# A change to a kernel

A Trainium2 kernel in raw Bass. Each change is traced through the code before it is run; then its result is given, and at the end why.

## The inputs

From the reference program:

~~~python
D_MODEL = 1024
BATCH = 1
SEQ = 256
DEPTH = 2
MEM_LEN = 256
EPS = 1e-6
D_FF = 2816
CONV_WIDTH = 3
CONV_CH = D_MODEL // 2
SWA_HEADS = 8
SWA_KV_HEADS = 2
SWA_HEAD_DIM = 64
WINDOW = 128
MOBA_HEADS = 8
MOBA_KV_HEADS = 4
MOBA_HEAD_DIM = D_MODEL // MOBA_HEADS
MOBA_BLOCK = 256
MOBA_TOPK = 3
MOBA_Q_CHUNK = 16
REL_BUCKETS = 32
REL_MAX_DIST = 128
REL_HEADS = SWA_HEADS
XA_HEADS = 4
XA_HEAD_DIM = 128
XA_W = XA_HEADS * XA_HEAD_DIM
N_EVEN = (DEPTH + 1) // 2
N_ODD = DEPTH // 2
SWA_Q_W = SWA_HEADS * SWA_HEAD_DIM
SWA_KV_W = SWA_KV_HEADS * SWA_HEAD_DIM
EVEN_IN = 3 * CONV_CH + SWA_Q_W + 2 * SWA_KV_W
EVEN_MIX = CONV_CH + SWA_Q_W
MOBA_Q_W = MOBA_HEADS * MOBA_HEAD_DIM
MOBA_KV_W = MOBA_KV_HEADS * MOBA_HEAD_DIM
ODD_IN = MOBA_Q_W + 2 * MOBA_KV_W
DEPTH_2 = 1
CHUNK = 64
D_PLE = 256
D_CONV = 512
CONV_WIDTH_2 = 31
N_HEADS_GLA = 4
D_GLA_K = 256
D_GLA_V = 512
HEAD_K = D_GLA_K // N_HEADS_GLA
HEAD_V = D_GLA_V // N_HEADS_GLA
GATE_RANK = 16
GATE_TAU = 16.0
def setup_inputs(seed=0):
    out = dict(first_inputs(seed))
    for name, value in second_inputs(seed + 1).items():
        if name != "x":
            out[name + "_2"] = value
    return out
def setup_inputs(seed=0):
    import zlib
    import numpy as np
    out = dict(_drawn_inputs(seed))
    spreads = {}
    factors = {'ffn1_norm': 3.516,
     'ev_sinks': 4.247,
     'xa_norm': 8.0,
     'mem_norm': 8.0,
     'ffn2_norm': 5.214,
     'conv_b_2': 3.878,
     'conv_ln_g_2': 3.096,
     'conv_ln_b_2': 8.0,
     'gate_b_2': 3.905,
     'gla_norm_2': 3.432,
     'ffn2_norm_2': 3.567,
     'ple_norm_2': 7.155}
    for name, (base, spread) in spreads.items():
        noise = np.random.default_rng([zlib.crc32(name.encode()), seed]).standard_normal(out[name].shape)
        drawn = base * np.exp(spread * noise) if base else spread * noise
        out[name] = __import__('jax').numpy.asarray(drawn.astype(out[name].dtype))
    for name, factor in factors.items():
        out[name] = (out[name] * factor).astype(out[name].dtype)
    return out
~~~

## The kernel

This version passes the check below. Parts that the changes do not touch are left out, as marked.

~~~python
from contextlib import ExitStack
import numpy as np
import concourse.bass as bass
from concourse import mybir
P = 128
T = 256
NT = T // P
D = 1024
KD = D // P
FF = 2816
# ... lines 11 to 19 stand in the diff
NAT_BEFORE_2 = 7 + 4 + 2 + 4
ACC_BEFORE_PLE = 3 * 11
ROOT_SCALE = 0.5 * 0.375 ** 3
RAW = 3
SPL = 6
LEAD = SPL - 1
# ... lines 26 to 61 left out
    def next(self, name, n=1):
        self.seen[name] += n
        self.eng.wait_ge(self.sems[name], self.seen[name])
    def skip(self, name, n):
        self.seen[name] += n
def build(nc, a, out):
# ... lines 68 to 131 left out
    for u, (kind, _) in enumerate(units):
        in_slot[u % RAW] += 32 if kind == PAIRED else 16
        landed.append(in_slot[u % RAW])
    with ExitStack() as ctx:
# ... lines 136 to 140 left out
        x = sb("x", [P, NT, D])
        xT = sb("xT", [P, KD, 2, T], F32R)
        xT_hi, xT_lo = xT[:, :, 0, :], xT[:, :, 1, :]
        yT_hi = sb("yT_hi", [P, KD, T], F32R)
        yT_lo = sb("yT_lo", [P, KD, T], F32R)
# ... lines 146 to 155 left out
        diag = sb("diag", [P, NT, P])
        scale_row = sb("scale_row", [P, T])
# ... lines 158 to 162 left out
        bank = ctx.enter_context(nc.psum_tensor("bank", [P, 8, 512], F32))
# ... lines 164 to 176 left out
        mem_in = arena[:, 8192:10240].rearrange("p (t d) -> p t d", t=NT)
        junk = arena[:, 0:1024]
        result = arena[:, 0:2048].rearrange("p (t d) -> p t d", t=NT)
        prob = arena[:, 0:3072].rearrange("p (g c) -> p g c", c=512)
        probT = arena[:, 3072:6144].rearrange("p (g c) -> p g c", c=512)
# ... lines 182 to 185 left out
        q_sb = arena[:, 6144:8192].rearrange("p (h t) -> p h t", t=T)
        k_sb = arena[:, 8192:9216].rearrange("p (h t) -> p h t", t=T)
        v_sb = arena[:, 9216:10240].rearrange("p (t d) -> p t d", t=NT)
        mem_k = arena[:, 10240:11264].rearrange("p (h t) -> p h t", t=T)
        mem_v = arena[:, 11264:12288].rearrange("p (t d) -> p t d", t=NT)
        col_rows = arena[:, 2176:2432].rearrange("p (a c) -> p a c", a=2)
        swa_k, swa_v = k_sb[:, 0, :], arena[:, 9216:9472].rearrange("p (t d) -> p t d", t=NT)
# ... lines 193 to 203 left out
        g_v = arena[:, 4224:5248].rearrange("p (t d) -> p t d", t=NT)
        g_r = arena[:, 5248:6272].rearrange("p (t d) -> p t d", t=NT)
# ... lines 206 to 218 left out
        o_nat = arena[:, 9344:10368].rearrange("p (t d) -> p t d", t=NT)
        p_in = arena[:, 6144:6656].rearrange("p (t c) -> p t c", t=NT)
        squares = arena[:, 7168:9216].rearrange("p (t d) -> p t d", t=NT)
        ple_gate = arena[:, 9216:11264].rearrange("p (t d) -> p t d", t=NT)
        def tap_diag(tile, j):
            hi, lo = (memT_hi, memT_lo) if tile == 2 else (yT_hi, yT_lo)
# ... lines 225 to 228 left out
        names = """vectors_loaded first_gains_loaded first_gains_psum x_loaded x1_loaded first_part_loaded second_part_loaded first_hi_ready first_lo_ready mem_loaded table_loaded sinks_loaded gain_loaded rank_loaded
# ... lines 230 to 232 left out
            hi_ready lo_ready half_done
            residual mean_sq mem_normed diag_ready scale_psum scale_ready scaled xT_psum xT_hi_ready xT_lo_ready acc_ready
            gate_part_ready up_part_ready gate_summed up_summed gate_scaled up_scaled act_gate_ready hidden_ready hidden_hi_ready hidden_lo_ready
            q_ready proj_sb nat_sb scores max_ready exp_ready probs_ready probT_psum probT_even probT_odd
            out_psum y_hi_ready y_lo_ready conv_v_ready conv_ready conv_tap dve_step act_step
            rank_psum decays gla_operands gla_scores score_ready kv_psum states_ready ln_ready
            k_nat_psum k_nat_ready glu_ready conv_psum conv_evac o_square gated mean_psum var_in var_psum gate_ready gate_added with_gain final_sq_ready final_rstd_ready act_result dve_result""".split()
        sem = {n: ctx.enter_context(nc.semaphore(n)) for n in names}
        raw_ready = [ctx.enter_context(nc.semaphore(f"raw_ready{i}")) for i in range(RAW)]
        block = ctx.enter_context(nc.Block())
        def d_bank(t, n):
            return bank[:, 4 + 2 * t + n, :]
        def y_bank(t, half):
            return t if half else 4 + t
        def raw_half(v):
            kind = units[v // 2][0]
            slot = raw[:, (v // 2) % RAW, :]
            hi, lo = w_hi[:, v % SPL, :], w_lo[:, v % SPL, :]
            if kind == ROWS:
                return slot[:, (v % 2) * HALF:(v % 2 + 1) * HALF], hi, lo
            if kind == COLS:
                src = slot.rearrange("p (k f) -> p k f", k=KD)[:, :, (v % 2) * P:(v % 2 + 1) * P]
                return src, *(m.rearrange("p (k f) -> p k f", k=KD) for m in (hi, lo))
# ... lines 256 to 265 left out
        def _(sp):
            def load(u, src, i=None):
                slot = u % RAW
                if u >= RAW:
                    ready = 2 * (u - RAW) + 2
                    sp.wait_ge(sem["lo_ready"], ready if i is None else ready + LOOP_HALVES * i)
# ... lines 272 to 297 left out
            while u < len(units):
                if done < len(ffns) and u == ffns[done][0]:
                    _, gate, up, down = ffns[done]
# ... lines 301 to 336 left out
        def _(pool):
# ... lines 338 to 364 left out
            pool.wait_ge(sem["scale_ready"], 2)
            for n, m in enumerate((conv_c[:, 0, :], conv_u, conv_c[:, 1, :], conv_u, conv_b[:, 0, :], conv_b[:, 1, :])):
                pool.wait_ge(sem["nat_sb"], (1, 2, 4, 5, 6, 7)[n])
                m = m.rearrange("p (s t) -> p s t", s=2)
                pool.tensor_tensor(m, m, scale_row[:, None, :].to_broadcast([P, 2, T]), ALU.mult)\
# ... lines 370 to 372 left out
            pool.wait_ge(sem["half_done"], 2 * ffns[3][0])
# ... lines 374 to 388 left out
            for tile in range(DVE_TILES, 4):
                hi, lo = (memT_hi, memT_lo) if tile == 2 else (yT_hi, yT_lo)
# ... lines 391 to 396 left out
            pool.wait_ge(sem["scale_ready"], 8)
            for n in range(2):
                pool.wait_ge(sem["nat_sb"], NAT_BEFORE_2 + 1 + 2 * n)
                m = glu[:, 2 * n:2 * n + 2, PAD:PAD + T]
                pool.tensor_tensor(m, m, scale_row[:, None, :].to_broadcast([P, 2, T]), ALU.mult)\
# ... lines 402 to 404 left out
        def _(act):
            c = Counter(act, sem)
            v_next = [0]
            def split(i=None, v=None):
                v = v_next[0] if v is None else v
                if v >= n_half:
                    return
                slot = (v // 2) % RAW
                if v % 2 == 0:
                    need = landed[v // 2]
                    act.wait_ge(raw_ready[slot], need if i is None else need + 16 * LOOP_HALVES // 2 // RAW * i)
                if v >= SPL:
                    need = v - SPL + 1
                    act.wait_ge(sem["half_done"], need if i is None else need + LOOP_HALVES * i)
                src, hi, _ = raw_half(v)
                act.activation(hi, src, ACT.Copy).then_inc(sem["hi_ready"], 1)
                if i is None:
                    v_next[0] += 1
            def splits(n):
                for _ in range(n):
                    split()
# ... lines 426 to 433 left out
            def xT_his(gain, hi, by_bank=False, ks=range(KD)):
                for k in ks:
# ... lines 436 to 442 left out
                    last = act.activation(hi[:, k, :], src, ACT.Copy, scale=gain_of(gain, k))
                    if not by_bank or k % 2:
                        last.then_inc(sem["xT_hi_ready"], 1)
            def norm(gain):
# ... lines 447 to 452 left out
                split()
            def ffn_step(f, j, i=None, after_sums=None, after_hidden=None):
                g_half = f.v0 + (4 + 6 * (j - 1) if j else 0)
                plus = (lambda k, n: k if i is None else k + n * i)
# ... lines 457 to 459 left out
                def gate_low():
                    act.wait_ge(sem["half_done"], plus(g_half + 2, LOOP_HALVES))
                    act.activation(gate_part[:, :, :], bank[:, 0:2, T:2 * T], ACT.Copy).then_inc(sem["gate_part_ready"], 1)
                def up_low():
                    act.wait_ge(sem["half_done"], plus(g_half + 4, LOOP_HALVES))
                    act.activation(up_part[:, :, :], bank[:, 2:4, T:2 * T], ACT.Copy).then_inc(sem["up_part_ready"], 1)
# ... lines 466 to 468 left out
                for n in range(2):
                    split(i, base + n)
                gate_low()
                split(i, base + 2)
                if j == 0:
                    up_low()
                    if after_sums is not None:
                        after_sums()
                    silu()
                else:
                    silu()
                    split(i, base + 3)
                    up_low()
                if j == NJ - 1:
                    split(i, base + 4)
                act.wait_ge(sem["hidden_ready"], plus(f.j0 + j + 1, 2))
                act.activation(hid_hi[:, 2 * jb:2 * jb + 2, :], hidden[:, jb, :].rearrange("p (s t) -> p s t", s=2),
                               ACT.Copy).then_inc(sem["hidden_hi_ready"], 1)
                if after_hidden is not None:
                    after_hidden()
                for n in range(5 if j == NJ - 1 else 4 if j else 3, n_splits):
                    split(i, base + n)
                if i is None:
                    v_next[0] = base + n_splits
            def memory_squares():
                act.wait_ge(sem["mem_loaded"], 16)
                for t in range(NT):
                    mean_square(t, mem_in, mem_sq)
            class Ffn:
                pass
            n_ffn = [0]
            def ffn(after_sums=None):
# ... lines 501 to 505 left out
                if n_ffn[0] == 6:
                    y_hi(1, lambda n: (yT_hi[:, 0:2, :], halves(bank[:, 5, :])))
# ... lines 508 to 518 left out
            def evac(n, dst, b, func=ACT.Copy, src=None):
                act.wait_ge(sem["half_done"], n)
                src = bank[:, b, :] if src is None else src
                act.activation(dst, src, func).then_inc(sem["nat_sb"], 1)
            def evac_nat(n, dst, b, func=ACT.Copy):
                act.wait_ge(sem["half_done"], n)
                for t in range(NT):
                    last = act.activation(dst[:, t, :], halves(bank[:, b, :])[:, t, :], func, scale=rstd[:, t:t + 1])
                last.then_inc(sem["nat_sb"], 1)
            def halves(m):
                return m.rearrange("p (s t) -> p s t", s=2)
            def evac_q(n, b):
                act.wait_ge(sem["half_done"], n)
                act.activation(q_sb[:, 2 * b:2 * b + 2, :], halves(bank[:, b, :]), ACT.Copy).then_inc(sem["q_ready"], 1)
            def softmax_exp(groups, sinks, from_psum=False):
                for g, (t, heads, nk) in enumerate(groups):
                    c.next("max_ready")
                    for n in range(len(heads)):
                        m = 4 * g + n
                        dst = prob[:, g, n * nk:(n + 1) * nk]
                        src = bank[:, XA_BANK + g, n * nk:(n + 1) * nk] if from_psum else dst
# ... lines 540 to 542 left out
                    if sinks:
                        nh = len(heads)
                        last = act.activation(sink_e[:, 4 * g:4 * g + nh], sink_in[:, 4 * g:4 * g + nh], ACT.Exp)
                    last.then_inc(sem["exp_ready"], 1)
                    yield g
            def probT_copies(groups, which):
# ... lines 549 to 555 stand in the diff
                    c.next("out_psum")
                    d, s = dst(n)
                    act.activation(d, s, ACT.Copy).then_inc(sem["y_hi_ready"], 1)
            for name, n, at in VECTORS[0:2]:
                act.dma_start(col_rows[at:at + n, 0, :], rows_of_vector(a[name])).then_inc(sem["first_gains_loaded"], 16)
            with nc.allow_non_contiguous_dma(reason="32 x 8 table"):
                act.dma_start(table[:, :], a["rel_bias"].rearrange("b h -> h b")).then_inc(sem["table_loaded"], 16)
            def first_split(v, ks, name):
                src, hi, _ = raw_half(v)
                act.activation(hi[:, ks, :], src[:, ks, :], ACT.Copy).then_inc(sem[name], 1)
# ... lines 566 to 589 left out
            v = v_next[0] - LEAD
            splits(3)
            evac_q(v + 2, 0)
            splits(2)
            evac_q(v + 4, 1)
            splits(2)
# ... lines 596 to 625 stand in the diff
                act.activation(yT_hi[:, 2 * n:2 * n + 2, :], halves(conv_y[:, n, :]), ACT.Copy).then_inc(sem["y_hi_ready"], 1)
            splits(6)
            def cross(l):
                norm(COL_OF["xa"] + KD * l)
                v = v_next[0] - LEAD
                splits(3)
# ... lines 632 to 639 left out
                for _ in softmax_exp(XA_GROUPS, False, from_psum=True):
                    pass
# ... lines 642 to 646 left out
                y_hi(2, lambda n: (yT_hi[:, 2 * n:2 * n + 2, :], halves(bank[:, XA_BANK + n, :])))
# ... lines 648 to 660 left out
            soft = softmax_exp(MOBA_GROUPS, False)
            for n in range(2):
                next(soft)
                evac_nat(v + 14 + 2 * n, v_sb[:, :, n * T:(n + 1) * T], 6 + n)
                splits(2)
            next(soft)
            evac(v + 18, mem_k[:, 0:2, :], 6, src=halves(bank[:, 6, :]))
            splits(2)
            next(soft)
            evac(v + 20, mem_k[:, 2:4, :], 7, src=halves(bank[:, 7, :]))
            for _ in soft:
                pass
            probT_copies(MOBA_GROUPS, 0)
            y_hi(4, lambda n: (yT_hi[:, 4 * (n // 2):4 * (n // 2) + 4, (n % 2) * P:(n % 2 + 1) * P],
                               bank[:, y_bank(n % 2, n // 2), :].rearrange("p (i q) -> p i q", i=4)))
# ... lines 676 to 679 left out
            def second_squares():
                for t in range(NT):
# ... lines 682 to 705 left out
            for n in range(2):
                evac(v + 8 + 4 * n, glu[:, 2 * n:2 * n + 2, PAD:PAD + T], 1 + 2 * n, src=halves(bank[:, 1 + 2 * n, :]))
                splits(2)
                act.wait_ge(sem["proj_sb"], PROJ_BEFORE_2 + 4 + n)
                m = sig_b[:, 2 * n:2 * n + 2, :]
                act.activation(m, m, ACT.Sigmoid).then_inc(sem["nat_sb"], 1)
# ... lines 712 to 719 left out
            act.activation(k_nat, bank[:, 4, :], ACT.Copy).then_inc(sem["k_nat_ready"], 1)
# ... lines 721 to 730 left out
            y_hi(2, lambda n: (yT_hi[:, 4 + 2 * n:6 + 2 * n, :], halves(bank[:, 2 + n, :])))
# ... lines 732 to 734 left out
            for pair in (slice(0, 2), slice(2, 4)):
                c.next("ln_ready")
                for n in range(pair.start, pair.stop):
# ... lines 738 to 742 left out
                act.activation(yT_hi[:, pair, :], conv_acc[:, pair, :], ACT.Copy).then_inc(sem["y_hi_ready"], 1)
# ... lines 744 to 764 left out
            act.activation(result[:, 0, :], result[:, 0, :], ACT.Copy, scale=final_rstd[:, 0:1])\
                .then_inc(sem["act_result"], 1)
            act.wait_ge(sem["half_done"], n_half)
# ... lines 768 to 773 left out
            act.activation(result[:, 1, 0:512], result[:, 1, 0:512], ACT.Copy, scale=final_rstd[:, 1:2])\
# ... lines 775 to 778 left out
        def _(dve):
# ... lines 780 to 784 left out
            def split(i=None, v=None):
                v = v_next[0] if v is None else v
                if v >= n_half:
                    return
                dve.wait_ge(sem["hi_ready"], v + 1 if i is None else v + 1 + LOOP_HALVES * i)
                src, hi, lo = raw_half(v)
                dve.tensor_tensor(lo, src, hi.bitcast(F32), ALU.subtract).then_inc(sem["lo_ready"], 1)
                if i is None:
                    v_next[0] += 1
            def splits(n):
                for _ in range(n):
                    split()
# ... lines 797 to 826 left out
            def norm(gain, scale, n_done, q_factor=None):
                xT_los(gain, xT_hi, xT_lo, ks=range(4))
                dve.wait_ge(sem["half_done"], n_done)
# ... lines 830 to 839 left out
            def first_norm():
                dve.wait_ge(sem["gain_loaded"], 16)
                for t in range(NT):
# ... lines 843 to 851 left out
            def scale_copy(b):
                c.next("scale_psum")
                link(dve.tensor_copy(scale_row[:, :], bank[:, b, 0:T]), "scale_ready")
            def scaled(n, dst, b):
                dve.wait_ge(sem["half_done"], n)
                dve.tensor_tensor(dst, halves(bank[:, b, :]), scale_row[:, None, :].to_broadcast([P, 2, T]), ALU.mult)\
                    .then_inc(sem["proj_sb"], 1)
            def residual_part(t, n, scale):
                part = x[:, t, n * 512:(n + 1) * 512]
                dve.scalar_tensor_tensor(part, d_bank(t, n), scale, part, ALU.mult, ALU.add)\
                    .then_inc(sem["residual"], 1)
            def add_residual(scale, between=None):
                for t, n in ((0, 0), (0, 1), (1, 0)):
                    c.next("acc_ready")
                    residual_part(t, n, scale)
                    if between is not None and (t, n) == (0, 0):
                        between()
            def ffn_step(f, j, i=None, after_hidden=None, late=False):
                g_half = f.v0 + (4 + 6 * (j - 1) if j else 0)
                plus = (lambda k, n: k if i is None else k + n * i)
# ... lines 872 to 874 left out
                both = scale_row[:, None, :].to_broadcast([P, 2, T])
# ... lines 876 to 888 left out
                if j == 0:
                    split(i, base)
# ... lines 891 to 894 left out
                    split(i, base + 1)
                    split(i, base + 2)
# ... lines 897 to 901 left out
                else:
                    for n in range(2):
                        split(i, base + n)
                    gate_sum()
                    split(i, base + 2)
                    gate_scale()
                    split(i, base + 3)
# ... lines 909 to 914 left out
                if j == NJ - 1:
                    split(i, base + 4)
# ... lines 917 to 920 left out
                if after_hidden is not None:
                    after_hidden()
                if j == NJ - 1:
                    split(i, base + 5)
                    add_residual(0.5, between=lambda: split(i, base + 6))
                else:
                    for n in range(4 if j else 3, n_splits):
                        split(i, base + n)
                if i is None:
                    v_next[0] = base + n_splits
            class Ffn:
                pass
            n_ffn = [0]
            def ffn(late=False):
# ... lines 935 to 938 left out
                if n_ffn[0] == 6:
                    y_lo(1, lambda n: (yT_lo[:, 0:2, :], halves(bank[:, 5, :]), yT_hi[:, 0:2, :]))
# ... lines 941 to 953 left out
            def logits(groups, sinks, biased):
                for g, (t, heads, nk) in enumerate(groups):
                    c.next("scores")
                    nh = len(heads)
                    m = slice(4 * g, 4 * g + nh)
                    if biased:
                        dst = prob[:, g, :].rearrange("p (h k) -> p h k", k=nk)
                        link(dve.scalar_tensor_tensor(dst, bank[:, g, :].rearrange("p (h k) -> p h k", k=nk),
                                                      q_scale[:, t:t + 1],
                                                      bias[:, heads[0]:heads[0] + nh, T - nk:T], ALU.mult, ALU.add))
                        link(dve.tensor_reduce(top[:, m], dst, AX.X, ALU.max))
                    else:
                        link(dve.tensor_reduce(top[:, m], bank[:, XA_BANK + g, :].rearrange("p (h k) -> p h k", k=nk),
                                               AX.X, ALU.max))
                    if sinks:
                        link(dve.scalar_tensor_tensor(neg_max[:, m], top[:, m], -1.0,
                                                      neg_sink[:, heads[0]:heads[0] + nh], ALU.mult, ALU.min))
                        dve.tensor_tensor(sink_in[:, m], sink[:, heads[0]:heads[0] + nh], neg_max[:, m], ALU.add)\
# ... lines 972 to 978 left out
            def normalise(groups, sinks):
                for g, (t, heads, nk) in enumerate(groups):
                    c.next("exp_ready")
                    nh = len(heads)
# ... lines 983 to 986 left out
                    for n in range(nh):
                        p = prob[:, g, n * nk:(n + 1) * nk]
                        last = dve.tensor_scalar(p, p, inv[:, 4 * g + n:4 * g + n + 1], None, ALU.mult)
                    last.then_inc(sem["probs_ready"], 1)
                    yield g
            def probT_copies(groups, which):
# ... lines 993 to 999 stand in the diff
                    lo, src, hi = dst(n)
                    dve.tensor_tensor(lo, src, hi.bitcast(F32), ALU.subtract).then_inc(sem["y_lo_ready"], 1)
            def memory_scale():
                c.next("mean_sq", 2)
                rsqrt(mem_rstd, mem_sq, small[:, 4:6], small[:, 6:8])
                for t in range(NT):
# ... lines 1006 to 1043 left out
            split()
# ... lines 1045 to 1050 left out
            def conv_taps(n):
                y = halves(conv_y[:, n, :])
                w = COL_OF["conv_w"]
                for i in range(2):
                    ch = 2 * n + i
                    link(dve.tensor_scalar(y[:, i, :], conv_v[:, i, 0:T], cols[:, w + ch:w + ch + 1], None, ALU.mult))
                    for j in (1, 2):
# ... lines 1058 to 1088 stand in the diff
                dve.wait_ge(sem["scaled"], 5 + n)
                dve.tensor_tensor(conv_y[:, n, :], conv_y[:, n, :], conv_b[:, n, :], ALU.mult)\
                    .then_inc(sem["conv_ready"], 1)
            split()
            y_lo(2, lambda n: (yT_lo[:, 2 * n:2 * n + 2, :], halves(conv_y[:, n, :]), yT_hi[:, 2 * n:2 * n + 2, :]))
            v = v_next[0] - LEAD
# ... lines 1095 to 1097 left out
            def cross(l, end):
                norm(COL_OF["xa"] + KD * l, scale=1.0, n_done=end, q_factor=128.0 ** -0.5)
                splits(6 if l == 0 else 2)
                for _ in logits(XA_GROUPS, False, False):
                    pass
                splits(2)
                for _ in normalise(XA_GROUPS, False):
                    pass
                splits(3)
                probT_copies(XA_GROUPS, 1)
                y_lo(2, lambda n: (yT_lo[:, 2 * n:2 * n + 2, :], halves(bank[:, XA_BANK + n, :]),
                                   yT_hi[:, 2 * n:2 * n + 2, :]))
# ... lines 1110 to 1130 left out
            soft = logits(MOBA_GROUPS, False, True)
            norms = normalise(MOBA_GROUPS, False)
            next(soft)
            next(soft)
            splits(2)
            next(soft)
            next(norms)
            splits(2)
            next(soft)
            next(norms)
            splits(2)
            next(soft)
            next(norms)
            next(soft)
            splits(2)
            for _ in norms:
                pass
            probT_copies(MOBA_GROUPS, 1)
            y_lo(4, lambda n: (yT_lo[:, 4 * (n // 2):4 * (n // 2) + 4, (n % 2) * P:(n % 2 + 1) * P],
                               bank[:, y_bank(n % 2, n // 2), :].rearrange("p (i q) -> p i q", i=4),
                               yT_hi[:, 4 * (n // 2):4 * (n // 2) + 4, (n % 2) * P:(n % 2 + 1) * P]))
# ... lines 1152 to 1163 left out
            split()
            scale_copy(7)
            dve.wait_ge(sem["half_done"], v + 2)
            dve.tensor_tensor(rank_x[:, :], bank[:, 0, 0:T], scale_row[:, :], ALU.mult).then_inc(sem["proj_sb"], 1)
            split()
# ... lines 1169 to 1189 left out
            dve.wait_ge(sem["proj_sb"], P1 + 3)
# ... lines 1191 to 1201 left out
            for n in range(2):
                dve.wait_ge(sem["nat_sb"], NAT_BEFORE_2 + 2 + 2 * n)
# ... lines 1204 to 1219 left out
            for n in range(8):
                taps(1 + 3 * n, 4 + 3 * n)
                split()
# ... lines 1223 to 1243 left out
            dve.wait_ge(sem["nat_sb"], NAT_BEFORE_2 + 8)
            link(dve.tensor_tensor(g_r[:, :, :], g_r[:, :, :], gla_gain[:, None, :].to_broadcast([P, NT, 512]), ALU.mult))
            c.next("o_square", 2)
            for h in range(2):
                link(dve.tensor_reduce(o_ms[:, 4 * h:4 * h + 4], score[:, h, :].rearrange("p (n t) -> p n t", n=4),
                                       AX.X, ALU.add))
# ... lines 1250 to 1258 left out
            y_lo(2, lambda n: (yT_lo[:, 4 + 2 * n:6 + 2 * n, :], halves(bank[:, 2 + n, :]), yT_hi[:, 4 + 2 * n:6 + 2 * n, :]))
# ... lines 1260 to 1268 left out
            for pair in pairs:
                dve.tensor_tensor(centred[:, pair, :], centred[:, pair, :], ln_rstd[:, None, :].to_broadcast([P, 2, T]),
                                  ALU.mult).then_inc(sem["ln_ready"], 1)
            split()
            y_lo(2, lambda n: (yT_lo[:, pairs[n], :], conv_acc[:, pairs[n], :], yT_hi[:, pairs[n], :]))
# ... lines 1274 to 1281 left out
            dve.wait_ge(sem["half_done"], n_half - 4)
            def gated(t, c0, c1, part):
                gate = ple_gate[:, t, c0:c1]
                dve.wait_ge(sem["gate_ready"], part + 1)
                link(dve.tensor_tensor(gate, gate, d_bank(t, c0 // 512)[:, c0 % 512:c0 % 512 + c1 - c0], ALU.mult))
# ... lines 1287 to 1325 left out
        def _(pe):
            c = Counter(pe, sem)
            v_next = [0]
            def split_ready(v, i):
                pe.wait_ge(sem["lo_ready"], v + 1 if i is None else v + 1 + LOOP_HALVES * i)
# ... lines 1331 to 1339 left out
            X, Y, MEM, HID = (xT_hi, xT_lo), (yT_hi, yT_lo), (memT_hi, memT_lo), (hid_hi, hid_lo)
            def opening(vs, product, before_last=None):
# ... lines 1342 to 1349 left out
                for n in range(len(vs)):
                    if n == len(vs) - 1 and before_last is not None:
# ... lines 1352 to 1356 left out
                    last.then_inc(sem["half_done"], 1)
            def two_units(before_last=None):
                vs = [take() for _ in range(4)]
                opening(vs, lambda n, k: products(bank[:, n // 2, (n % 2) * T:(n % 2 + 1) * T], w_cols(vs[n], k),
                                                  xk(X, k), n % 2 == 0 and k == 0, k == KD - 1, shared=True), before_last)
            def transposed(v, dst, xs, i=None):
                split_ready(v, i)
                for k in range(KD):
                    last = products(dst, w_cols(v, k), xk(xs, k), k == 0, k == KD - 1)
                last.then_inc(sem["half_done"], 1)
# ... lines 1367 to 1374 left out
            def wide(v, b, i):
# ... lines 1376 to 1378 left out
                last.then_inc(sem["half_done"], 1)
            def natural(v, dst, xs):
                split_ready(v, None)
                for t in range(NT):
                    for k in range(KD):
                        last = products(dst[:, t, :], tuple(m[:, k, t * P:(t + 1) * P] for m in xs), w_cols(v, k),
                                        k == 0, k == KD - 1)
                last.then_inc(sem["half_done"], 1)
            def take():
                v_next[0] += 1
                return v_next[0] - 1
            def col_unit(b, xs):
                for f in range(2):
                    transposed(take(), bank[:, b, f * T:(f + 1) * T], xs)
            def nat_unit(b, xs):
                v = take()
                split_ready(take(), None)
                slot = v % SPL
                for t in range(NT):
                    for k in range(KD):
                        last = products(bank[:, b, t * UC:(t + 1) * UC], tuple(m[:, k, t * P:(t + 1) * P] for m in xs),
# ... lines 1400 to 1408 stand in the diff
                last.then_inc(sem["half_done"], 1)
            def x_transposes(t, ks):
                for k in ks:
                    last = pe.transpose(bank[:, k, t * P:(t + 1) * P], x[:, t, k * P:(k + 1) * P], ident[:, :])
                    if t == 1:
# ... lines 1414 to 1418 left out
            def last_rows(v, ys, tile):
                split_ready(v + 1, None)
                def group(t, n, ss):
                    for s in ss:
                        last = products(d_bank(t, n), tuple(m[:, tile + s, t * P:(t + 1) * P] for m in ys),
                                        w_cols(v + s, n, 512), False, s == 1)
                        if t == 1 and n == 1:
                            last.then_inc(sem["half_done"], 1)
# ... lines 1427 to 1440 left out
            def row_units(n_tiles, ys):
                for tile in range(n_tiles - 2):
                    row_half(take(), d_bank, ys, tile, tile == 0, False)
                last_rows(take(), ys, n_tiles - 2)
                take()
# ... lines 1446 to 1450 left out
            def ffn(late=False, first_up=None, loaded=False):
# ... lines 1452 to 1454 left out
                def gate_up(j, i=None):
                    v = v0 + 4 + 6 * (j - 1)
                    for n in range(4):
                        if j == 1 and n == (3 if late else 1):
                            scale_broadcast(4)
                        if j == 3 and i is None and n in (0, 2):
                            c.next("xT_lo_ready", 2)
                        if n in (0, 2):
                            ready = j0 + j
                            pe.wait_ge(sem["up_summed" if n else "gate_summed"], ready if i is None else ready + 2 * i)
                        wide(v + n, n, i)
                def down(j, v, i=None, between=None):
                    ready = j0 + j + 1
                    pe.wait_ge(sem["hidden_lo_ready"], ready if i is None else ready + 2 * i)
# ... lines 1469 to 1471 left out
                    for s in range(2):
                        row_half(v + s, d_bank, HID, 2 * (j % 2) + s, j == 0 and s == 0, False, i)
                        if s == 0 and between is not None:
                            between()
                if loaded:
                    for pair in ((0, 1), (2, 3)):
                        for n in pair:
# ... lines 1479 to 1483 left out
                            if n == 0:
                                pe.wait_ge(sem["x1_loaded"], 16)
                                for t in range(NT):
                                    x_transposes(t, range(4, KD))
                        for n in pair:
# ... lines 1489 to 1493 left out
                            last.then_inc(sem["half_done"], 1)
# ... lines 1495 to 1498 left out
                if first_up is not None:
                    first_up()
                gate_up(1)
                if first_up is not None:
                    c.next("y_lo_ready")
# ... lines 1504 to 1514 left out
                down(NJ - 1, v0 + FFN_HALVES - 2)
                v_next[0] = v0 + FFN_HALVES
            def score_groups(groups, q_of, k_of, which=None, b0=0):
                for g in range(len(groups)) if which is None else which:
                    t, heads, nk = groups[g]
# ... lines 1520 to 1530 stand in the diff
                for g, (t, heads, nk) in enumerate(groups):
                    c.next("probT_odd" if g % 2 else "probT_even")
                    for n, h in enumerate(heads):
                        for kb in range(nk // P):
                            blk = n * (nk // P) + kb
                            last = pe.matmul(out_of(h, t), v_of(h, kb), probT[:, g, blk * P:(blk + 1) * P],
                                             start=kb == 0, stop=kb == nk // P - 1)
                        if (t, h) in last_of:
                            last.then_inc(sem["out_psum"], 1)
# ... lines 1540 to 1548 left out
            def memory():
# ... lines 1550 to 1552 left out
                for k in range(KD):
                    for t in range(NT):
# ... lines 1555 to 1558 left out
            def transpose_p():
                pe.wait_ge(sem["p_loaded"], 16)
                for k in range(2):
                    for t in range(NT):
                        last = pe.transpose(bank[:, 5, k * T + t * P:k * T + (t + 1) * P],
                                            p_in[:, t, k * P:(k + 1) * P], ident[:, :])
                last.then_inc(sem["out_psum"], 1)
# ... lines 1566 to 1570 left out
            pe.wait_ge(sem["x_loaded"], 16)
            for k in range(4):
                for t in range(NT):
                    x_transposes(t, (k,))
            ffn(loaded=True)
            two_units()
# ... lines 1577 to 1605 stand in the diff
            last_rows(take(), Y, 2)
            take()
            def cross(l):
                two_units()
# ... lines 1610 to 1623 stand in the diff
                       ((1, 1), (1, 3)))
                c.next("y_lo_ready")
                for tile in (0, 1):
                    row_half(take(), d_bank, Y, tile, tile == 0, False)
                c.next("y_lo_ready")
                last_rows(take(), Y, 2)
                take()
# ... lines 1631 to 1634 left out
            col_unit(2, X)
            scale_broadcast(7)
            for b in (3, 4, 5):
                col_unit(b, X)
            for which in ((0, 1, 2), (3, 4, 5)):
                c.next("q_ready", 3 if which[0] == 0 else 1)
                c.next("proj_sb")
                score_groups(MOBA_GROUPS, lambda h, t: q_sb[:, h, t * P:(t + 1) * P],
                             lambda h, nk: k_sb[:, h // 2, 0:nk], which)
            for b in (6, 7):
                nat_unit(b, X)
# ... lines 1646 to 1655 stand in the diff
            c.next("y_lo_ready", 2)
            for tile in (4, 5):
                row_half(take(), d_bank, Y, tile, False, False)
            last_rows(take(), Y, 6)
            take()
            cross(1)
            ffn()
            ffn(late=True)
            rank_v = (take(), take())
            q_v = (take(), take())
            def rank_half(n, first_wait):
                split_ready(rank_v[n], None)
                for k in range(4 * n, 4 * n + 4):
                    if first_wait:
                        c.next("xT_lo_ready")
                    last = products(bank[:, 0, 0:T], w_cols(rank_v[n], k % 4), xk(X, k), k == 0, k == KD - 1)
                last.then_inc(sem["half_done"], 1)
            def q_part(n, ks):
                split_ready(q_v[n], None)
                for k in ks:
                    last = products(bank[:, 1, n * T:(n + 1) * T], w_cols(q_v[n], k), xk(X, k), n == 0 and k == 0,
# ... lines 1677 to 1683 left out
            q_part(0, range(4, KD)).then_inc(sem["half_done"], 1)
            q_part(1, range(4, KD)).then_inc(sem["half_done"], 1)
            scale_broadcast(7)
            col_unit(6, X)
            c.next("proj_sb")
# ... lines 1689 to 1693 left out
            c.next("proj_sb")
            for b in (1, 2, 3, 4):
                col_unit(b, X)
            c.next("decays")
            nat_unit(7, X)
            nat_unit(0, X)
            c.next("proj_sb", 3)
            c.next("nat_sb", 4)
            nat_unit(1, X)
            nat_unit(2, X)
            c.next("nat_sb", 4)
            def tile_at(m, i, tt, h):
                return m[64 * h:64 * h + 64, i * T + tt * P:i * T + (tt + 1) * P]
            for b, (k, q) in ((0, (k_neg, q_dec)), (2, (k_pos, q_neg))):
                c.next("gla_operands")
                for h in range(2):
                    for tt in range(NT):
# ... lines 1711 to 1716 left out
            for tt in range(NT):
# ... lines 1718 to 1742 left out
            for h in range(2):
                for tt in range(NT):
# ... lines 1745 to 1754 left out
            last.then_inc(sem["out_psum"], 1)
            conv_tile(3, 6)
            c.next("gated", 2)
            for head in range(4):
                for tt in range(NT):
# ... lines 1760 to 1763 left out
                    last.then_inc(sem["out_psum"], 1)
# ... lines 1765 to 1769 left out
            c.next("y_lo_ready", 2)
            row_half(take(), d_bank, Y, 4, True, False)
# ... lines 1772 to 1775 left out
            for tile in (5, 6, 7):
                row_half(take(), d_bank, Y, tile, False, False)
            c.next("y_lo_ready")
            for tile in (0, 1):
                row_half(take(), d_bank, Y, tile, False, False)
            c.next("y_lo_ready")
            last_rows(take(), Y, 2)
            take()
# ... lines 1784 to 1786 left out
            for tile in range(4):
                v = take()
                split_ready(v, None)
                for t in range(NT):
                    for n in range(2):
                        if tile == 0:
                            c.next("xT_lo_ready")
                        last = products(gate_bank(t, n), tuple(m[:, tile, t * P:(t + 1) * P] for m in X),
                                        w_cols(v, n, 512), tile == 0, False)
                last.then_inc(sem["half_done"], 1)
# ... lines 1797 to 1799 left out
            for tile in range(2):
                row_half(take(), d_bank, Y, tile, tile == 0, tile == 1)
            vs = [take() for _ in range(4)]
            split_ready(vs[-1], None)
            for t in range(NT):
                for n in range(2):
                    for v, tile in zip(vs, range(4, KD)):
                        last = products(gate_bank(t, n), tuple(m[:, tile, t * P:(t + 1) * P] for m in X),
                                        w_cols(v, n, 512), False, tile == KD - 1)
                        if t == 1 and n == 1:
                            last.then_inc(sem["half_done"], 1)
# ... lines 1811 to 1826 left out
~~~

## The check

Each version is built for the chip and then run in the instruction-level simulator with its race detector on. The run must end, and the outputs must be finite and agree with the reference within bounds. A version can fail by a data race, a semaphore race, a deadlock, NaN or inf, wrong values, a read of memory that it has not written, or a refusal by the build. The simulator fills memory that was never written with NaN and refuses most reads of bytes that still belong to an earlier tile.

## Change 1, to the kernel above

~~~diff
--- before.py
+++ after.py
@@ -11,9 +11,10 @@
 UC = 256
 NJ = FF // UC
 HALF = 1024
-SWA_GROUPS = [g for h in (0, 4)
-              for g in ((0, [h, h + 1, h + 2, h + 3], 128), (1, [h, h + 1], 256), (1, [h + 2, h + 3], 256))]
-MOBA_GROUPS = SWA_GROUPS
+MOBA_GROUPS = [g for h in (0, 4)
+               for g in ((0, [h, h + 1, h + 2, h + 3], 128), (1, [h, h + 1], 256), (1, [h + 2, h + 3], 256))]
+SWA_GROUPS = [MOBA_GROUPS[n] for n in (0, 3, 1, 4, 2, 5)]
+PROBT_BANK = (0, 1, 6, 7, 2, 3)
 XA_GROUPS = [(t, [h, h + 1], 256) for h in (0, 2) for t in range(2)]
 XA_BANK = 2
 PROJ_BEFORE_2 = 1 + 2
@@ -549,7 +550,7 @@
                 for g in range(len(groups)):
                     c.next("probT_psum")
                     if g % 2 == which:
-                        act.activation(probT[:, g, :], bank[:, (6 + g) % 8, :], ACT.Copy)\
+                        act.activation(probT[:, g, :], bank[:, PROBT_BANK[g], :], ACT.Copy)\
                             .then_inc(sem["probT_even"], 1)
             def y_hi(n_banks, dst):
                 for n in range(n_banks):
@@ -596,30 +597,29 @@
             evac(v + 6, conv_c[:, 0, :], 6)
             splits(2)
             evac(v + 8, conv_u, 7)
-            splits(2)
+            splits(1)
             act.wait_ge(sem["half_done"], v + 10)
             for t in range(NT):
-                last = act.activation(swa_v[:, t, :], bank[:, 3, t * P:(t + 1) * P], ACT.Copy,
+                last = act.activation(swa_v[:, t, :], bank[:, 5, t * P:(t + 1) * P], ACT.Copy,
                                       scale=rstd[:, t:t + 1])
             last.then_inc(sem["nat_sb"], 1)
+            splits(1)
             soft = softmax_exp(SWA_GROUPS, True)
-            next(soft)
-            next(soft)
+            for _ in range(4):
+                next(soft)
             evac(v + 12, conv_c[:, 1, :], 6)
             splits(2)
+            next(soft)
             next(soft)
             act.wait_ge(sem["conv_v_ready"], 1)
             evac(v + 14, conv_u, 7)
             splits(2)
-            next(soft)
             evac(v + 16, conv_b[:, 0, :], 6)
             splits(2)
-            next(soft)
-            next(soft)
             evac(v + 18, conv_b[:, 1, :], 7)
             probT_copies(SWA_GROUPS, 0)
-            y_hi(4, lambda n: (yT_hi[:, 4 + 2 * (n // 2):6 + 2 * (n // 2), (n % 2) * P:(n % 2 + 1) * P],
-                               bank[:, y_bank(n % 2, n // 2), 0:T].rearrange("p (i q) -> p i q", i=2)))
+            y_hi(4, lambda n: (yT_hi[:, 4 + 2 * (n % 2):6 + 2 * (n % 2), (n // 2) * P:(n // 2 + 1) * P],
+                               bank[:, y_bank(n // 2, n % 2), 0:T].rearrange("p (i q) -> p i q", i=2)))
             splits(2)
             for n in range(2):
                 act.wait_ge(sem["conv_ready"], n + 1)
@@ -993,7 +993,7 @@
                 for g in range(len(groups)):
                     c.next("probT_psum")
                     if g % 2 == which:
-                        dve.tensor_copy(probT[:, g, :], bank[:, (6 + g) % 8, :]).then_inc(sem["probT_odd"], 1)
+                        dve.tensor_copy(probT[:, g, :], bank[:, PROBT_BANK[g], :]).then_inc(sem["probT_odd"], 1)
             def y_lo(n_banks, dst):
                 for n in range(n_banks):
                     c.next("y_hi_ready")
@@ -1058,31 +1058,32 @@
                         wj = w + 4 * j + ch
                         link(dve.scalar_tensor_tensor(y[:, i, :], conv_v[:, i, j:j + T], cols[:, wj:wj + 1],
                                                       y[:, i, :], ALU.mult, ALU.add))
+            dve.wait_ge(sem["half_done"], v + 9)
+            dve.tensor_tensor(swa_k, bank[:, 4, 0:T], scale_row[:, :], ALU.mult).then_inc(sem["proj_sb"], 1)
             conv_product(0)
-            dve.wait_ge(sem["half_done"], v + 9)
-            dve.tensor_tensor(swa_k, bank[:, 2, 0:T], scale_row[:, :], ALU.mult).then_inc(sem["proj_sb"], 1)
-            splits(2)
+            split()
             conv_taps(0)
             dve.wait_ge(sem["bias_masked"], 1)
             soft = logits(SWA_GROUPS, True, True)
             norms = normalise(SWA_GROUPS, True)
             next(soft)
             next(soft)
-            next(soft)
-            splits(2)
-            next(soft)
+            split()
+            for _ in soft:
+                pass
+            next(norms)
             next(norms)
             splits(2)
-            next(soft)
-            next(soft)
+            next(norms)
             next(norms)
             splits(2)
             for _ in norms:
                 pass
             probT_copies(SWA_GROUPS, 1)
-            y_lo(4, lambda n: (yT_lo[:, 4 + 2 * (n // 2):6 + 2 * (n // 2), (n % 2) * P:(n % 2 + 1) * P],
-                               bank[:, y_bank(n % 2, n // 2), 0:T].rearrange("p (i q) -> p i q", i=2),
-                               yT_hi[:, 4 + 2 * (n // 2):6 + 2 * (n // 2), (n % 2) * P:(n % 2 + 1) * P]))
+            y_lo(4, lambda n: (yT_lo[:, 4 + 2 * (n % 2):6 + 2 * (n % 2), (n // 2) * P:(n // 2 + 1) * P],
+                               bank[:, y_bank(n // 2, n % 2), 0:T].rearrange("p (i q) -> p i q", i=2),
+                               yT_hi[:, 4 + 2 * (n % 2):6 + 2 * (n % 2), (n // 2) * P:(n // 2 + 1) * P]))
+            splits(2)
             conv_product(1)
             conv_taps(1)
             for n in range(2):
@@ -1400,9 +1401,11 @@
                                         tuple(m[:, slot:slot + 2, k * P:(k + 1) * P] for m in (w_hi, w_lo)),
                                         k == 0, k == KD - 1)
                 last.then_inc(sem["half_done"], 2)
-            def row_half(v, out_of, ys, tile, start, stop, i=None):
+            def row_half(v, out_of, ys, tile, start, stop, i=None, before_second=None):
                 split_ready(v, i)
                 for t in range(NT):
+                    if t == 1 and before_second is not None:
+                        before_second()
                     for n in range(2):
                         last = products(out_of(t, n), tuple(m[:, tile, t * P:(t + 1) * P] for m in ys),
                                         w_cols(v, n, 512), start, stop)
@@ -1520,11 +1523,20 @@
                     for n, h in enumerate(heads):
                         last = pe.matmul(bank[:, b0 + g, n * nk:(n + 1) * nk], q_of(h, t), k_of(h, nk), start=True, stop=True)
                     last.then_inc(sem["scores"], 1)
+            def score_pair(groups, pair, q_of, k_of):
+                (t, heads, nk), (_, others, _) = (groups[g] for g in pair)
+                for n in range(len(heads)):
+                    for g, h in zip(pair, (heads[n], others[n])):
+                        last = pe.matmul(bank[:, g, n * nk:(n + 1) * nk], q_of(h, t), k_of(h, nk), start=True, stop=True)
+                        if n == len(heads) - 1:
+                            last.then_inc(sem["scores"], 1)
             def transpose_probs(groups):
                 for g, (t, heads, nk) in enumerate(groups):
+                    if PROBT_BANK[g] in (6, 7):
+                        c.next("nat_sb")
                     c.next("probs_ready")
                     for blk in range(4):
-                        last = pe.transpose(bank[:, (6 + g) % 8, blk * P:(blk + 1) * P],
+                        last = pe.transpose(bank[:, PROBT_BANK[g], blk * P:(blk + 1) * P],
                                             prob[:, g, blk * P:(blk + 1) * P], ident[:, :])
                     last.then_inc(sem["probT_psum"], 1)
             def values(groups, v_of, out_of, last_of):
@@ -1577,29 +1589,32 @@
             scale_broadcast(5)
             col_unit(6, X)
             col_unit(7, X)
-            transposed(take(), bank[:, 2, 0:T], X)
-            natural(take(), bank[:, 3, 0:T].rearrange("p (t f) -> p t f", t=NT), X)
+            pe.wait_ge(sem["scale_ready"], 2)
+            transposed(take(), bank[:, 4, 0:T], X)
+            natural(take(), bank[:, 5, 0:T].rearrange("p (t f) -> p t f", t=NT), X)
             c.next("q_ready", 2)
             c.next("proj_sb")
-            c.next("nat_sb", 3)
-            score_groups(SWA_GROUPS,
-                         lambda h, t: q_sb[64 * (h // 4):64 * (h // 4) + 64, h % 4, t * P:(t + 1) * P],
-                         lambda h, nk: swa_k[64 * (h // 4):64 * (h // 4) + 64, 0:nk])
+            for pair in ((0, 1), (2, 3), (4, 5)):
+                if 5 in pair:
+                    c.next("nat_sb", 3)
+                score_pair(SWA_GROUPS, pair,
+                           lambda h, t: q_sb[64 * (h // 4):64 * (h // 4) + 64, h % 4, t * P:(t + 1) * P],
+                           lambda h, nk: swa_k[64 * (h // 4):64 * (h // 4) + 64, 0:nk])
             col_unit(6, X)
             col_unit(7, X)
             for b in (6, 7):
                 c.next("nat_sb")
                 col_unit(b, X)
-            c.next("nat_sb", 2)
-            head_ends = ((0, 3), (1, 3), (0, 7), (1, 7))
             transpose_probs(SWA_GROUPS)
             values(SWA_GROUPS, lambda h, kb: swa_v[:, kb, 64 * (h // 4):64 * (h // 4) + 64],
                    lambda h, t: bank[64 * (h % 2):64 * (h % 2) + 64, y_bank(t, h // 4),
-                                     (h % 4 // 2) * P:(h % 4 // 2 + 1) * P], head_ends)
-            for tile in (4, 6):
-                c.next("y_lo_ready", 2)
-                row_half(take(), d_bank, Y, tile, tile == 4, False)
-                row_half(take(), d_bank, Y, tile + 1, False, False)
+                                     (h % 4 // 2) * P:(h % 4 // 2 + 1) * P], ((0, 3), (0, 7), (1, 3), (1, 7)))
+            c.next("y_lo_ready")
+            row_half(take(), d_bank, Y, 4, True, False, before_second=lambda: c.next("y_lo_ready", 2))
+            row_half(take(), d_bank, Y, 5, False, False)
+            c.next("y_lo_ready")
+            for tile in (6, 7):
+                row_half(take(), d_bank, Y, tile, False, False)
             c.next("y_lo_ready", 2)
             for tile in (0, 1):
                 row_half(take(), d_bank, Y, tile, False, False)
@@ -1610,14 +1625,14 @@
                 if l == 0:
                     for b in (4, 5):
                         col_unit(b, MEM)
-                    c.next("nat_sb", 2)
                 for which in ((0, 1), (2, 3)):
                     c.next("q_ready")
+                    if l == 0:
+                        c.next("nat_sb")
                     score_groups(XA_GROUPS, lambda h, t: q_sb[:, h, t * P:(t + 1) * P], lambda h, nk: mem_k[:, h, :],
                                  which, XA_BANK)
                 for b in (6, 7):
                     nat_unit(b, MEM)
-                c.next("nat_sb", 2)
                 transpose_probs(XA_GROUPS)
                 values(XA_GROUPS, lambda h, kb: mem_v[:, kb, h * P:(h + 1) * P],
                        lambda h, t: bank[:, XA_BANK + h // 2, (h % 2) * T + t * P:(h % 2) * T + (t + 1) * P],
@@ -1646,10 +1661,10 @@
             for b in (6, 7):
                 c.next("nat_sb")
                 col_unit(b, MEM)
-            c.next("nat_sb", 2)
             transpose_probs(MOBA_GROUPS)
             values(MOBA_GROUPS, lambda h, kb: v_sb[:, kb, (h // 2) * P:(h // 2 + 1) * P],
-                   lambda h, t: bank[:, y_bank(t, h // 4), (h % 4) * P:(h % 4 + 1) * P], head_ends)
+                   lambda h, t: bank[:, y_bank(t, h // 4), (h % 4) * P:(h % 4 + 1) * P],
+                   ((0, 3), (1, 3), (0, 7), (1, 7)))
             c.next("y_lo_ready", 2)
             for tile in range(4):
                 row_half(take(), d_bank, Y, tile, tile == 0, False)
~~~

### Trace

1. Hunks in the diff's order.
 - Constants: `MOBA_GROUPS` keeps the old order, `SWA_GROUPS` becomes items 0, 3, 1, 4, 2, 5, and `PROBT_BANK = (0, 1, 6, 7, 2, 3)` is new.
 - ACT and DVE `probT_copies`: source bank is now `PROBT_BANK[g]`.
 - ACT section: `swa_v` read from bank 5, splits and `next(soft)` moved, `y_hi` order changed.
 - DVE section: `swa_k` read from bank 4 before `conv_product(0)`, logits/norms/splits reordered, `y_lo` order changed, two splits moved after it.
 - `row_half`: new `before_second` hook at t == 1.
 - PE: `score_pair`; `nat_sb` waits inside `transpose_probs`.
 - PE SWA: `scale_ready` wait, k and v into banks 4 and 5, paired scores, new `last_of`, new row waits.
 - PE cross and MOBA: `nat_sb` waits relocated, MOBA's `last_of` written out.

2. Group order. SWA is now g0 (t0, heads 0-3), g1 (t0, 4-7), g2 (t1, 0-1), g3 (t1, 4-5), g4 (t1, 2-3), g5 (t1, 6-7). Each pair shares t and nk, so `score_pair` taking t and nk from the first group is right. Its matmuls use partitions 0-63 for one group and 64-127 for the other. The Trainium skill's PSUM page forbids different row tiles in one bank at once; here the pair writes banks 0/1, 2/3 or 4/5, always two banks. `scores` is raised for the even group and then the odd, as `logits` consumes it.

3. Are banks 4 and 5 free for k and v? Bank 5 holds the scale broadcast, which `scale_copy` reads; `pe.wait_ge(sem["scale_ready"], 2)` covers it, 2 being the count Pool also uses for this scale row. For a cycle: DVE must make `scale_row` before the `swa_k` multiply, which waits v + 9, a half that PE issues after its new wait. The exact position of the copy is left out, but nothing printed puts a later PE product before it. Scores g4 and g5 overwrite banks 4 and 5: `proj_sb` covers `swa_k`, and `c.next("nat_sb", 3)` before pair (4, 5) covers `swa_v`. This closes.

4. `nat_sb` totals on PE. SWA: 3 + 1 + 1, then one each at g2 and g3, total 7, as before. Cross 0: 1 + 1 + 2 = 4, as before. MOBA: 1 + 1 + 2. Cross 1: 2. In cross 0, groups 0 and 1 need `mem_k` heads 0-1 and banks 2, 3; groups 2 and 3 need the second evacuation and banks 4, 5. The ACT lines for cross 0's evacuations are left out; with bank 4 evacuated first, as PE produces it, one wait each suffices.

5. Transposes and values. Bank 0 and 1 scores are consumed before `probs_ready` 1 and 2; banks 2 and 3 before 5 and 6; banks 6 and 7 are held by the moved `nat_sb` waits. SWA values go to `y_bank(t, h // 4)`: g0 to bank 4, g1 to bank 0, g2 to 5, g3 to 1, g4 to 5, g5 to 1. Bank 0's probabilities (g0) were copied before g0's values began, and bank 1's (g1) before g1's. MOBA writes bank 0 at g3 and bank 1 at g4, also after those copies. Cross writes banks 2 and 3, not transpose banks there. This closes.

6. Does the new ACT/DVE order cycle? DVE takes logits 0 and 1, one split, then logits 2-5; ACT needs only `max_ready` 1-4 for its four exponentials, then evacuates v + 12. PE's scores 4, 5 need ACT's third `nat_sb`, which is issued before `soft`. ACT's extra split precedes those exponentials, so DVE's single split is fed. The later pairs of DVE splits follow norms whose exponentials ACT has already issued. No cycle appears.

7. Output order. `last_of` is (0,3), (0,7), (1,3), (1,7). Finished banks come out as 4 (g0), 0 (g1), 5 (g4), 1 (g5). `y_hi` trip n reads `y_bank(n // 2, n % 2)`: n0 bank 4, n1 bank 0, n2 bank 5, n3 bank 1. The destination tiles 4 + 2(n % 2) and token half n // 2 match. Values and layout agree.

8. The new row wait. PE runs `c.next("y_lo_ready")` and then
 `row_half(take(), d_bank, Y, 4, True, False, before_second=...)`.
 With t = 0, n = 0 the output is `d_bank(0, 0)` = bank 4; n0's two reads of bank 4 are finished by the first `y_lo_ready`. With t = 0, n = 1 the output is `d_bank(0, 1)`, and `return bank[:, 4 + 2 * t + n, :]` gives bank 5. Bank 5 is the source of trip n2, the third. Does any wait cover n2's reads? `before_second` asks for two more increments, but runs only at t == 1, after both t = 0 outputs. The earlier code waited for 2 with n0 = bank 4 and n1 = bank 5, so it had covered both.

9. Could another wait cover it? `row_half` starts with `split_ready(v, i)`, that is `lo_ready` at v + 1. If DVE split tile 4's weights only after `y_lo(4)`, the order would hold indirectly. Let the section start at half v. PE uses 4 + 4 + 1 + 1 + 8 = 18 halves before rows, so tile 4 is half v + 18 and needs `lo_ready` v + 19. DVE's absolute count passes through left-out lines, but printed ones bound it. PE needs v + 18 splits before the transposes, and `probT_copies` on DVE waits for those, so at least v + 18 precede `y_lo`. Six splits stand between the `swa_k` multiply and `y_lo`, three after it up to `v = v_next[0] - LEAD`. If that later v is the first row half (v + 18), the pointer is v + 23 there, hence v + 20 before `y_lo`.

10. Cross-check from ACT: 5 + 3 + 2 + 2 + 2 + 1 + 1 + 2 + 2 + 2 = v + 22 before its `y_hi`. The old DVE code had two more splits before `y_lo` than the new: v + 20 + 2 = v + 22, matching ACT. So v + 18 is split before `y_lo`, and `split_ready` gives no order on bank 5. Only a DVE count of exactly v + 18 would close it, which agrees with neither figure.

11. Consequence. After DVE's n0 subtraction PE may write bank 5 with start=True while ACT's n2 copy and DVE's n2 subtraction still have to read it. DVE's n2 is queued behind n0 and n1, so on the natural schedule the write can come first. The PSUM page requires guarding by bank × quadrant and describes such overlaps as collisions. Values would also be spoiled, but the unordered accesses come first.

12. Remaining places. Tile 4 at t = 1 writes banks 6 and 7, whose last readers were the probT copies, already waited on. Tile 5 at t = 0 needs n0, and at t = 1 needs n2, both covered. Tiles 6 and 7 wait for the fourth increment. MOBA keeps its own y order and a wait of 2 before rows, so banks 4 and 5 are covered there.

13. Forecast. The wait counts, group remapping and engine orders hold. The fault is the t = 0, n = 1 product of tile 4 into bank 5, guarded by one `y_lo_ready` where bank 5's readers raise the third. The expected first failure is a data race on PSUM bank 5; the residual doubt is the left-out DVE split count.

Verdict before the run: it fails with a data race (chance of passing: 8 in 100).

### Result

The version failed with a data race.

~~~text
PsumBankConflict: PSUM bank conflict (core 0): Activation READ(bank) and the earlier PE WRITE(bank) both use PSUM bank 5, partitions 0-31, and nothing orders them: the earlier instruction is PE instruction #1555 and engine Activation is only synchronized with PE instructions through #1545.
Prior Instruction I-7000 :  PE Matmult out=[dt.float32@bank_set+2560:[[4096, 128], [1, 512]]] in=[dt.float32r@w_hi_set+512:[[6144, 128], [1, 512]], dt.float32r@yT_lo_set+1024:[[2048, 128], [1, 128]]] start_tensor_calc=False stop_tensor_calc=False tile_size=(128, 128) tile_position=(0, 0) 
Current Instruction I-1238 : ACT Activation wait:S[out_psum]>=3 out=[dt.float32r@yT_hi_set+1152:[[2048, 128], [256, 2], [1, 128]]] in=[dt.float32@bank_set+2560:[[4096, 128], [1, 256]], 0, 1, 0] func=ActivationFunctionType.Copy  update:S[y_hi_ready]++1
~~~

## Trying a fix

Step 8 found this. PE's write #1555, to bank 5 at offset 2560, is `d_bank(0, 1)` of tile 4; the Activation read writing `yT_hi_set+1152` is trip n2. PE needs the third `y_lo_ready` before that product; moving the hook there keeps bank 4's early start.

~~~diff
--- before.py
+++ after.py
@@ -1405,7 +1405,7 @@
                 split_ready(v, i)
                 for t in range(NT):
-                    if t == 1 and before_second is not None:
-                        before_second()
                     for n in range(2):
+                        if (t, n) == (0, 1) and before_second is not None:
+                            before_second()
                         last = products(out_of(t, n), tuple(m[:, tile, t * P:(t + 1) * P] for m in ys),
                                         w_cols(v, n, 512), start, stop)
~~~

The first `y_lo_ready` still frees bank 4 and gives tile 4's first token half. The two further increments now precede any write to bank 5, so trips n1 and n2 have been read by both engines. The PE total stays four, and n0 to n2 need only `values`, already issued, so no cycle arises. Only this call passes a hook. The remaining risk is a second fault hidden behind the first, in left-out lines or in the moved splits. Chance of passing: 84 in 100.

The patched version passed the check.

The run confirms that nothing else in the check was hidden behind the race; the patched version was not run on a chip. The patch cures the fault: bank 5's readers are now ordered before tile 4's second product. Only the bank 4 product keeps the early start; the bank 5 product, still of the first token half, waits for trip n2, so its overlap with n1 and n2 is given up. No other printed place passes `before_second`.

## Why change 1 failed

The deciding rule, in the message and the Trainium skill's PSUM page, is that two engines' accesses to one bank and quadrant need ordering. Before the change PE waited for two increments, and trips n0 and n1 read banks 4 and 5, the two that the t = 0 pass writes. A chip could be harmed, if the timing lets the write overlap or precede the read: a collision, or n2 reading overwritten values (not run).

The trace in hindsight. The forecast was right, and by the real cause. Step 8 decided it. Steps 9 and 10 rested partly on left-out split counts and an assumed later `v`; the message settles that doubt, since ACT had no order with the PE write and `split_ready` therefore gave none. Step 3's position of the scale copy and step 4's order of cross 0's evacuations also lay in left-out lines; the patched version keeps both, which supports them in the simulator only. Step 12's other banks likewise stayed clean there.

To carry over. When a change reorders how PSUM banks are drained and splits one wait into several, list the banks the next product writes between the waits, and check that each bank's last reader is covered by the count reached so far.
